# A change to a kernel

A Trainium2 kernel in raw Bass. Each change is traced through the code before it is run; then its result is given, and at the end why.

## The inputs

From the reference program:

~~~python
D_MODEL = 1024
BATCH = 1
SEQ = 512
DEPTH = 1
DEC_BATCH = 8
DEC_SEQ = 1
PAST_LEN = 1024
PAGE_SIZE = 128
LRU_WIDTH = D_MODEL
LRU_BLOCKS = 16
LRU_BLOCK = LRU_WIDTH // LRU_BLOCKS
CONV_W = 4
LRU_C = 8.0
N_HEADS = 16
N_KV = 4
GROUP = N_HEADS // N_KV
HEAD_DIM = 64
WINDOW = 128
NEG_INF = -1e30
N_GROUPS = 4
EXPERTS_PER_GROUP = 8
N_EXPERTS = N_GROUPS * EXPERTS_PER_GROUP
TOP_K = 2
EXPERT_FF = D_MODEL // 2
MOE_BLOCK = 128
ALPHA = (2 * DEPTH) ** 0.25
BETA = (8 * DEPTH) ** -0.25
LN_EPS = 1e-5
SPLITS = (LRU_WIDTH, LRU_WIDTH, N_HEADS * HEAD_DIM, N_KV * HEAD_DIM, N_KV * HEAD_DIM, D_MODEL, D_MODEL)
IN_WIDTH = sum(SPLITS)
kernel_name = "hawk_swa_sink_hiermoe_deepnorm_step"
~~~

The reference program's inputs, by name, type and shape:

~~~text
x_prompt: float32 [1, 512, 1024]
x_sample: float32 [8, 1, 1024]
cache_k: float32 [8, 128, 4, 64]
cache_v: float32 [8, 128, 4, 64]
state_conv: float32 [8, 3, 1024]
state_lru_h: float32 [8, 1024]
w_in: float32 [1024, 5632]
b_in: float32 [5632]
w_conv: float32 [4, 1024]
b_conv: float32 [1024]
w_rg: float32 [16, 64, 64]
b_rg: float32 [16, 64]
w_ig: float32 [16, 64, 64]
b_ig: float32 [16, 64]
lru_lambda: float32 [1024]
sinks: float32 [16]
w_lru_out: float32 [1024, 1024]
w_attn_out: float32 [1024, 1024]
w_o: float32 [1024, 1024]
ln1_g: float32 [1024]
ln1_b: float32 [1024]
w_group: float32 [1024, 4]
b_group: float32 [4]
w_router: float32 [1024, 32]
b_router: float32 [32]
w_gate: float32 [32, 1024, 512]
w_up: float32 [32, 1024, 512]
w_down: float32 [32, 512, 1024]
ln2_g: float32 [1024]
ln2_b: float32 [1024]
~~~

## The kernel

This version passes the check below. Parts that the changes do not touch are left out, as marked.

~~~python
from contextlib import ExitStack
import concourse.bass as bass
from concourse import mybir
F32 = mybir.dt.float32
F32R = mybir.dt.float32r
BF16 = mybir.dt.bfloat16
U32 = mybir.dt.uint32
I32 = mybir.dt.int32
ALU = mybir.AluOpType
ACT = mybir.ActivationFunctionType
AX = mybir.AxisListType
P = 128
D = 1024
KT = D // P
SEQ = 512
NS = 8
T = SEQ + NS
HT = T // 2
TT = 5
ROWS = [P, P, P, P, NS]
CONV = 4
NQ, NKV, GRP, HD, WIN = 16, 4, 4, 64, 128
NB = SEQ // WIN
# ... lines 24 to 33 left out
XPW = 3 + SEQ + NS * CONV
XCW = XPW - 3
XS = SEQ + 3
BODY = 6
# ... lines 38 to 43 stand in the diff
         + [("gl", i) for i in range(4, 8)] + [("lo", i) for i in range(4, 8)]
         + [("ga", i) for i in range(4)] + [("ao", i) for i in range(4)]
         + [("ga", i) for i in range(4, 8)] + [("ao", i) for i in range(4, 8)]
         + [("wo", i) for i in range(8)])
NT = len(TILES)
FIRST = {kind: min(t for t in range(NT) if TILES[t][0] == kind) for kind in dict(TILES)}
W_IN_COL = {"lx": 0, "ly": D, "q": 2 * D, "k": 3 * D, "v": 3 * D + 256, "gl": 3 * D + 512, "ga": 4 * D + 512}
BROW = {"lx": 0, "ly": 8, "q": 16, "k": 24, "v": 26, "gl": 28, "ga": 36}
R_WCONV, R_BCONV, R_BRG, R_BIG, R_LAM, NVEC = 44, 76, 84, 92, 100, 108
LAST = {"lx": "act", "k": "act", "v": "act", "q": "act", "ly": "act", "gl": "act", "ga": "act",
        "lo": "dve", "ao": "dve", "wo": "act"}
AFTER = {}
def _place(t, *steps):
# ... lines 57 to 77 stand in the diff
    STEPS += AFTER.get(_t, [])
def build(nc, A, O):
    ctx = ExitStack()
    with ctx:
        base = 16512
        def at(name, shape, dt, off):
            return nc.alloc_sbuf_tensor_at(name, shape, dt, offset=base + off)
        def sem(name):
            return ctx.enter_context(nc.semaphore(name))
        KB2 = T * 4
        oA, oB, oC, oD = 0, 33280, 67328, 102144
        oE, oF, oG, oH, oI, oJ = 126720, 139136, 147456, 172032, 188416, 204800
# ... lines 90 to 92 left out
        attH = at("attH", [P, 8, T], F32R, oB)
        vT = at("vT", [P, 2, T], F32, oB + 6 * KB2)
        gT = at("gT", [P, 8, XCW], F32, oB + 8 * KB2)
        attL = at("attL", [P, 8, T], F32R, oB + 8 * KB2)
# ... lines 97 to 102 left out
        vec = at("vec", [NVEC, P], F32, oC + 4096 * 5)
        st = at("st", [32, D], F32, oC + 4096 * 6)
        xp = at("xp", [P, 8, XPW], F32, oD)
# ... lines 106 to 111 left out
        vtok = at("vtok", [P, NB, 256], F32, oE + 4 * KB2)
# ... lines 113 to 115 left out
        oc = at("oc", [XPW - SEQ, D], F32, oF)
        qz = at("qz", [P, 16, 32], F32, oF)
# ... lines 118 to 125 stand in the diff
        kwin = at("kwin", [P, 256], F32, oI + 12288)
        snew = at("snew", [NS, 512], F32, oI + 13312)
# ... lines 128 to 135 stand in the diff
        colh = at("colh", [P, 16], F32, oJ + 1984)
        sk8 = at("sk8", [P, NQ], F32, oJ + 2048)
# ... lines 138 to 141 left out
        lam = at("lam", [P, 4, 8], F32, oJ + 2496)
# ... lines 143 to 212 left out
        pair = [ctx.enter_context(nc.psum_tensor(f"ps{n}", [P, 2, 512], F32)) for n in range(4)]
        flat = [p[:, :, :].rearrange("p a b -> p (a b)") for p in pair]
        bank = [pair[n // 2][:, n % 2, :] for n in range(8)]
# ... lines 216 to 219 left out
        s_vec, s_st, s_wg, s_snk, s_snr = sem("vec_loaded"), sem("state_loaded"), sem("gate_w_loaded"), sem("sinks_loaded"), sem("row_sinks_loaded")
# ... lines 221 to 225 left out
        s_vT, s_col = sem("vectors_transposed"), sem("vectors_in_columns")
        s_stT, s_stc = sem("states_transposed"), sem("states_placed")
        s_cf = sem("decay_ready")
        s_lamE = sem("lambda_exp")
        s_lam = sem("lambda_ready")
        s_hi, s_lo = sem("w_hi"), sem("w_lo")
        s_proj = sem("tile_projected")
        s_eva, s_evd = sem("tile_read_by_act"), sem("tile_read_by_dve")
        s_cv = sem("conv_done")
        s_gate = sem("gates_projected")
        s_sig = sem("gates_activated")
# ... lines 237 to 242 left out
        s_ocT, s_ocv, s_ohT, s_ohv = sem("conv_state_T"), sem("conv_state"), sem("h_T"), sem("h_state")
        s_kv_out = sem("kv_stored")
        s_oc_out, s_oh_out = sem("conv_stored"), sem("h_stored")
        s_copy = sem("cache_copied")
        s_ck, s_cv_ld = sem("cache_k_loaded"), sem("cache_v_loaded")
        s_sc, s_ttr, s_nm = sem("scores"), sem("scores_masked"), sem("neg_max")
        s_ex, s_nrm = sem("exps"), sem("probs")
        s_tr, s_pa, s_pd = sem("probs_T"), sem("probs_T_by_act"), sem("probs_T_by_dve")
        s_pv, s_atth, s_attl = sem("attended"), sem("att_hi"), sem("att_lo")
        s_skT, s_ska, s_skd = sem("cache_T"), sem("cache_T_act"), sem("cache_T_dve")
        s_qz, s_ss, s_sm, s_se, s_sn = sem("sample_q"), sem("sample_scores"), sem("sample_max"), sem("sample_exp"), sem("sample_probs")
        s_spT, s_spc, s_spv, s_sah, s_sal = sem("sample_pT"), sem("sample_pT_copied"), sem("sample_pv"), sem("sample_att_hi"), sem("sample_att_lo")
# ... lines 255 to 275 left out
        s_z2, s_sd2, s_y2, s_y3 = sem("ln2_stats"), sem("ln2_root"), sem("ln2_scaled"), sem("y_ready")
        s_yo = [sem(f"y_stored{n}") for n in range(2)]
# ... lines 278 to 284 stand in the diff
        def emptied(t):
# ... lines 286 to 301 stand in the diff
            return ap[:, SEQ + 3:XCW + 3:CONV] if False else ap[:, XS:XCW:CONV]
        NUNIT = len(_UNITS)
        def uses(i, c, r):
# ... lines 305 to 325 stand in the diff
            w_ao = A["w_attn_out"].rearrange("(P a h c) n -> P a c h n", P=2, a=2, h=4)
            w_o = A["w_o"].rearrange("(k p) n -> p k n", p=P)
            def half_chunk(hc):
# ... lines 329 to 340 stand in the diff
                            sp.dma_start(dst[a * HD:(a + 1) * HD, 4 * p2:4 * p2 + 4, :],
                                         w_ao[p2, a, :, :, i * P:i * P + 256]).then_inc(s, 16)
                else:
# ... lines 344 to 353 stand in the diff
                blocks = src.rearrange("(k a) i j -> a i k j", a=2)
                for a in range(2):
                    sp.dma_start(dst[a * HD:(a + 1) * HD, :, a * HD:(a + 1) * HD], blocks[a, :, :, :]).then_inc(s_wg, 16)
            sp.dma_start(sk8[:, :], A["sinks"].rearrange("(a n) -> a n", a=1).to_broadcast([P, NQ])).then_inc(s_snk, 16)
            def chunk(c, e, j):
                n = 3 * j + c
                if c < 2:
                    src = A["w_gate" if c == 0 else "w_up"][bass.ds(e, 1), :, :]
                    src = src.rearrange("e (h p j) f -> p (e h) (j f)", h=2, p=P)
                    dst = slot[n][:, :, :].rearrange("p (h j) f -> p h (j f)", h=2)
                else:
                    src = A["w_down"][bass.ds(e, 1), :, :].rearrange("e (p j) d -> p (e j d)", p=P)
                    dst = slot[n][:, :, :].rearrange("p a b -> p (a b)")
                sp.dma_start(dst, src).then_inc(s_wx[n], 16)
            for hc in range(2, NT // 2):
                half_chunk(hc)
                if hc == 30:
                    sp.wait_ge(s_proj, 56)
                    chunk(0, 0, 0)
                    chunk(1, 0, 0)
                if hc == 32:
                    sp.wait_ge(s_proj, 60)
                    chunk(2, 0, 0)
                    chunk(0, 1, 1)
            sp.wait_ge(s_pv, NUNIT)
            for dst, src in ((lnG, A["ln1_g"]), (lnB, A["ln1_b"])):
                sp.dma_start(dst[:, :], src.rearrange("(a n) -> a n", a=1).to_broadcast([P, D])).then_inc(s_ln, 16)
            sp.wait_ge(s_rec, 8)
            sp.dma_start(wr[:, :, 0:NG], A["w_group"].rearrange("(k p) n -> p k n", p=P)).then_inc(s_ln, 16)
            sp.dma_start(wr[:, :, NG:], A["w_router"].rearrange("(k p) n -> p k n", p=P)).then_inc(s_ln, 16)
            sp.dma_start(rb[:, 0:NG], A["b_group"].rearrange("(a n) -> a n", a=1).to_broadcast([P, NG])).then_inc(s_ln, 16)
            sp.dma_start(rb[:, NG:], A["b_router"].rearrange("(a n) -> a n", a=1).to_broadcast([P, NE])).then_inc(s_ln, 16)
# ... lines 386 to 441 left out
            for n in range(TT):
# ... lines 443 to 446 left out
                dst = O["y_prompt"][0, n * P:(n + 1) * P, :] if n < 4 else O["y_sample"][:, 0, :]
# ... lines 448 to 615 left out
        def _(pe):
            mm = nc.tensor.matmul
            def passes(out_of, hi, lo, rhs_h, rhs_l):
                last = None
                for k in range(KT):
                    for n, (w, x) in enumerate(((hi, rhs_h), (hi, rhs_l), (lo, rhs_h))):
                        for a in range(2):
                            last = mm(out_of[:, a, 0:HT], w[:, k, :], x[:, k, a * HT:(a + 1) * HT],
                                      start=(k == 0 and n == 0), stop=(k == KT - 1 and n == 2))
                return last
            pe.wait_ge(s_cst, 3)
            for n in range(TT):
                r = ROWS[n]
                pe.wait_ge(s_x[n], 16)
                if n >= 2:
                    pe.wait_ge(s_xl, n - 1)
# ... lines 632 to 644 stand in the diff
                if t == 0:
                    pe.wait_ge(s_xl, TT)
                if kind == "lo" and i == 0:
                    pe.wait_ge(s_rec, 8)
                if kind == "ao" and i == 0:
                    pe.wait_ge(s_attl, NUNIT)
# ... lines 651 to 653 left out
                    pe.wait_ge(s_mg, 8)
                pe.wait_ge(s_hi, t + 1)
# ... lines 656 to 662 stand in the diff
                    pe.wait_ge(s_stc, 2)
                    pe.wait_ge(s_col, 1)
                else:
                    pe.wait_ge(s_sig, 3 * i - 1)
# ... lines 667 to 672 left out
            def kv():
                pe.wait_ge(s_sig, 3 * 7 + 2)
                pe.wait_ge(*emptied(11))
# ... lines 676 to 683 left out
            def conv_state():
                pe.wait_ge(s_kvd, 2)
                for k in range(KT):
                    last = nc.tensor.transpose(flat[2][0:XPW - SEQ, k * P:(k + 1) * P], xp[:, k, SEQ:XPW], ident[:, :])
# ... lines 688 to 695 stand in the diff
            def scores(u, par):
                p2, n = _UNITS[u]
                if par == 0:
                    if u == 0:
# ... lines 700 to 708 stand in the diff
                for h in range(GRP):
                    last = mm(pair[2][:, h // 2, (h % 2) * 256 + lo:(h % 2) * 256 + 256], qT[:, 4 * p2 + h, n * P:(n + 1) * P],
                              kz[:, p2, par, (n - 1) * P + lo:(n + 1) * P], start=True, stop=True)
                last.then_inc(s_sc, 1)
            def probs_t(u, par):
                p2, n = _UNITS[u]
                pe.wait_ge(s_nrm, 4 * (2 * u + par + 1))
                m = 2 * u + par
                if m == 0:
                    pe.wait_ge(s_kva, 1)
# ... lines 719 to 724 stand in the diff
                for kt in range(2):
                    if n == 0 and kt == 0:
                        continue
                    for h in range(GRP):
                        to = 6 + (kt if n else h // 2)
                        last = nc.tensor.transpose(bank[to][:, h * P:(h + 1) * P], sS[par][:, h, kt * P:(kt + 1) * P], ident[:, :])
# ... lines 731 to 749 stand in the diff
                    pe.wait_ge(s_skd, 1)
                for b in range(4 * r, 4 * r + 4):
                    for p2 in range(2):
                        last = nc.tensor.transpose(bank[6 + p2][:, (b % 4) * P:(b % 4 + 1) * P], cK[:, b, p2 * P:(p2 + 1) * P], ident[:, :])
                last.then_inc(s_skT, 1)
            def sample_scores():
# ... lines 756 to 758 left out
                pe.wait_ge(s_ohv, 2)
                for m in range(16):
                    last = mm(bank[4][32 * (m % 4):32 * (m % 4) + 32, (m // 4) * P:(m // 4 + 1) * P], qz[:, m, :],
                              kS[:, m % 2, m // 2, :], start=True, stop=True)
# ... lines 763 to 771 stand in the diff
                pe.wait_ge(s_cv_ld, 32)
                for m in range(16):
                    last = mm(bank[6][:, m * 8:(m + 1) * 8], cV[:, m // 2, (m % 2) * P:(m % 2 + 1) * P],
                              pTs[:, m // 4, 32 * (m % 4):32 * (m % 4) + 8], start=True, stop=True)
                last.then_inc(s_spv, 1)
            for step in STEPS:
                what, args = step[0], step[1:]
# ... lines 779 to 918 left out
                    pe.wait_ge(s_ov["h"], i + 1)
                    product_down(bank[5], hT[0], slot[2], s_ov["y"])
# ... lines 921 to 938 stand in the diff
                both = ps[:, :, 0:HT]
                if LAST[kind] == "act":
                    act.wait_ge(s_proj, t + 1)
                if kind in BROW:
                    bias = col[:, BROW[kind] + i:BROW[kind] + i + 1]
                if kind == "lx":
# ... lines 945 to 949 left out
                    sc.activation(xp[:, i, 3 + SEQ + 3:XPW:CONV], ps[:, 1, SEQ - HT:HT], ACT.Identity, bias=bias).then_inc(s_eva, 1)
                elif kind == "k":
# ... lines 952 to 956 left out
                    lo = SEQ - P - HT
                    sc.activation(kl[:, i, :], ps[:, 1, lo:HT], ACT.Identity, bias=bias).then_inc(s_eva, 1)
# ... lines 959 to 964 left out
                elif kind == "ly":
# ... lines 966 to 970 left out
                    sc.activation(y2[:, :], y2[:, :], ACT.Tanh, scale=0.7978845608028654).then_inc(s_yt, 1)
                elif kind in ("gl", "ga"):
# ... lines 973 to 975 left out
                    if kind == "gl" and i == 4:
                        act.wait_ge(*emptied(FIRST["lo"] + 3))
                    if kind == "ga" and i == 0:
                        act.wait_ge(*emptied(FIRST["ga"] - 1))
# ... lines 980 to 982 left out
                    sc.activation(halves(sg[:, i % 4, :]), both, ACT.Tanh, bias=b2, scale=0.5).then_inc(s_eva, 1)
                elif kind == "wo":
                    if i == 0:
                        act.wait_ge(s_mg, 8)
                    sc.activation(halves(mixT[:, i, :]), both, ACT.Copy, scale=0.5).then_inc(s_eva, 1)
            def gate(i):
# ... lines 989 to 993 left out
                sc.activation(aL[:, i, :].rearrange("p (a b) -> p a b", a=2), pair[2][:, :, 0:XCW // 2], ACT.Sigmoid,
                              bias=col[:, R_BRG + i:R_BRG + i + 1]).then_inc(s_sig, 1)
                sc.activation(si[i % 2][:, :].rearrange("p (a b) -> p a b", a=2), pair[3][:, :, 0:XCW // 2], ACT.Sigmoid,
# ... lines 997 to 1005 stand in the diff
                    act.wait_ge(s_om, 2 * (i + 1))
                    sc.activation(hL[:, i, :], hL[:, i, :], ACT.Sqrt).then_inc(s_rt, 1)
            def kv():
                act.wait_ge(s_kvT, 1)
                sc.activation(vtok[:, :, :].rearrange("p n c -> p (n c)"), flat[3], ACT.Copy).then_inc(s_kva, 1)
            def exps(u, par):
                p2, n = _UNITS[u]
                lo = 0 if n else P
                m = 2 * u + par
                act.wait_ge(s_nm, 2 * m + 2)
                for h in range(GRP):
                    sc.activation(sS[par][:, h, lo:256], sS[par][:, h, lo:256], ACT.Exp, bias=nm[:, par, h:h + 1],
                                  accum_out=dn[:, par, h:h + 1]).then_inc(s_ex, 1)
                sc.activation(es[:, par, :], es[:, par, :], ACT.Exp).then_inc(s_ex, 1)
            def probs_t(u, par):
                p2, n = _UNITS[u]
# ... lines 1022 to 1027 stand in the diff
                    sc.activation(pT[:, par, 1, 0:256], bank[6][:, 0:256], ACT.Copy).then_inc(s_pa, 1)
# ... lines 1029 to 1035 stand in the diff
                sc.activation(kS[:, 0, 4 * r:4 * r + 4, :], bank[6].rearrange("p (b w) -> p b w", b=4), ACT.Copy).then_inc(s_ska, 1)
            def sample_exps():
                act.wait_ge(s_sm, 7)
# ... lines 1039 to 1041 left out
                sc.activation(smx[:, 2, :], smx[:, 2, :], ACT.Exp).then_inc(s_se, 1)
            def sample_att():
                act.wait_ge(s_spv, 1)
                o = bank[6][:, 0:P].rearrange("p (b P a h) -> p P a h b", b=NS, P=2, a=2)
                for a in range(2):
                    half = slice(a * HD, (a + 1) * HD)
# ... lines 1048 to 1070 stand in the diff
                elif what == "tr":
                    probs_t(*args)
                elif what == "pv":
                    attend(*args)
# ... lines 1075 to 1083 left out
            def x1_t(n):
# ... lines 1085 to 1088 left out
                sc.activation(x1T[n % 2][:, :, 0:r], flat[2].rearrange("p (k c) -> p k c", k=KT)[:, :, 0:r], ACT.Copy).then_inc(s_x1c, 1)
# ... lines 1090 to 1097 left out
            sc.activation(g20[0][:, :, :], g20[0][:, :, :], ACT.Exp).then_inc(s_re, 1)
            act.wait_ge(s_rd, 2)
            sc.activation(w5[3][:, :], w5[3][:, :], ACT.Exp).then_inc(s_re, 1)
# ... lines 1101 to 1133 left out
            with act.If(n_over > 0):
                with act.Fori(0, NOV) as i:
                    act.wait_ge(s_ov["free"], i + 1)
                    act.wait_ge(s_ov["gu"], i + 1)
                    sc.activation(gu[0][:, :], bank[1], ACT.Copy).then_inc(s_ov["ge"], 1)
# ... lines 1139 to 1141 left out
                    sc.activation(ys[0][:, :], bank[5], ACT.Copy, scale=tabW[:, bass.ds(i + NE, 1)]).then_inc(s_ov["ye"], 1)
# ... lines 1143 to 1146 left out
        def _(dve):
            v = nc.vector
            dc = [0]
            def mark(ins):
                dc[0] += 1
                ins.then_inc(d_c, 1)
                return dc[0]
            def link(ins):
                dve.wait_ge(d_c, mark(ins))
            def split_x(n):
                r = ROWS[n]
# ... lines 1158 to 1164 stand in the diff
            dve.wait_ge(s_cst, 4)
            link(v.tensor_scalar(colh[:, :], col[:, 28:44], 0.5, None, ALU.mult))
            la = col[:, R_LAM:R_LAM + 8]
            link(v.tensor_scalar(lam[:, 2, :], la, -1.0, None, ALU.mult))
# ... lines 1169 to 1182 stand in the diff
            link(v.reciprocal(s_, s_))
            link(v.tensor_tensor(s_, s_, z_, ALU.mult))
# ... lines 1185 to 1189 left out
            link(v.tensor_tensor(p_, p_, s_, ALU.mult))
            link(v.tensor_scalar(lam[:, 2, :], lam[:, 2, :], 0.0, None, ALU.max))
# ... lines 1192 to 1202 stand in the diff
                    dve.wait_ge(s_stc, 2)
                if i >= 2:
# ... lines 1205 to 1209 left out
                for j in range(1, CONV):
                    r = R_WCONV + 8 * j + i
                    ins = v.scalar_tensor_tensor(out=x[:, :], in0=xp[:, i, j:j + XCW], scalar=col[:, r:r + 1], in1=x[:, :],
                                                 op0=ALU.mult, op1=ALU.add)
                    if j < CONV - 1:
                        link(ins)
                ins.then_inc(s_cv, 1)
            def gated(i):
# ... lines 1218 to 1225 stand in the diff
                    v.tensor_tensor(a2[:, :], aL[:, i, :], aL[:, i, :], ALU.mult).then_inc(s_om, 1)
# ... lines 1227 to 1234 stand in the diff
                    v.tensor_tensor_scan(hL[:, i, 0:SEQ], aL[:, i, 0:SEQ], gT[:, i, 0:SEQ], 0.0, ALU.mult, ALU.add).then_inc(s_h, 1)
                    link(v.tensor_tensor(h0[:, i, :], h0[:, i, :], sample_cols(aL[:, i, :]), ALU.mult))
                    v.tensor_tensor(hL[:, i, SEQ:T], h0[:, i, :], sample_cols(gT[:, i, :]), ALU.add).then_inc(s_h, 1)
            def kv():
# ... lines 1239 to 1241 left out
            def conv_state():
                dve.wait_ge(s_ocT, 1)
                for n in range(2):
                    v.tensor_copy(oc[:, n * 512:(n + 1) * 512], pair[2][0:XPW - SEQ, n, :]).then_inc(s_ocv, 1)
            def h_state():
                dve.wait_ge(s_ohT, 1)
                for n in range(2):
                    v.tensor_copy(oh[:, n * 512:(n + 1) * 512], pair[2][0:NS + 1, n, :]).then_inc(s_ohv, 1)
            def masked(u, par):
                p2, n = _UNITS[u]
                lo = 0 if n else P
                m = 2 * u + par
                dve.wait_ge(s_sc, m + 1)
# ... lines 1255 to 1264 stand in the diff
                for h in range(GRP):
                    head = (2 * p2 + par) * GRP + h
                    v.tensor_tensor_reduce(out=sS[par][:, h, lo:256], in0=pair[2][:, h // 2, (h % 2) * 256 + lo:(h % 2) * 256 + 256],
                                           in1=mask[:, lo:256], scale=HD ** -0.5, scalar=sk8[:, head:head + 1],
                                           op0=ALU.add, op1=ALU.max, accum_out=mx[:, par, h:h + 1]).then_inc(s_ttr, 1)
                dve.wait_ge(s_ttr, 4 * (m + 1))
                v.tensor_scalar(nm[:, par, :], mx[:, par, :], -1.0, None, ALU.mult).then_inc(s_nm, 1)
                g = (2 * p2 + par) * GRP
                v.tensor_tensor(es[:, par, :], sk8[:, g:g + GRP], mx[:, par, :], ALU.subtract).then_inc(s_nm, 1)
            def normal(u, par):
                p2, n = _UNITS[u]
                lo = 0 if n else P
                m = 2 * u + par
                dve.wait_ge(s_ex, 5 * (m + 1))
                link(v.tensor_tensor(dn[:, par, :], dn[:, par, :], es[:, par, :], ALU.add))
                link(v.reciprocal(dn[:, par, :], dn[:, par, :]))
                for h in range(GRP):
                    v.tensor_scalar(sS[par][:, h, lo:256], sS[par][:, h, lo:256], dn[:, par, h:h + 1], None, ALU.mult).then_inc(s_nrm, 1)
# ... lines 1283 to 1290 stand in the diff
                    v.tensor_copy(pT[:, par, 1, 256:512], bank[7][:, 256:512]).then_inc(s_pd, 1)
            def attend(u):
                p2, n = _UNITS[u]
# ... lines 1294 to 1300 stand in the diff
                v.tensor_copy(kS[:, 1, 4 * r:4 * r + 4, :], bank[7].rearrange("p (b w) -> p b w", b=4)).then_inc(s_skd, 1)
                if r == 1:
                    dve.wait_ge(s_ska, 2)
                    dve.wait_ge(s_skd, 2)
                    for p2 in range(2):
                        for a in range(2):
                            half = slice(a * HD, (a + 1) * HD)
                            v.tensor_copy(kS[half, p2, :, 0], kz[half, p2, a, SEQ:T]).then_inc(s_skd, 1)
                    dve.wait_ge(s_qz, 1)
                    dve.wait_ge(*emptied(FIRST["q"] + 7))
                    q4 = qz[:, :, :].rearrange("p (b P) (z a h) -> p P z a h b", P=2, a=2, h=4)
                    for p2 in range(2):
                        for a in range(2):
                            half = slice(a * HD, (a + 1) * HD)
                            v.tensor_copy(q4[half, p2, 0, a, :, :], qT[half, 4 * p2:4 * p2 + 4, SEQ:T]).then_inc(s_qz, 1)
# ... lines 1316 to 1322 stand in the diff
                v.tensor_reduce(smx[:, 0, :], sSm[:, :, :], AX.X, ALU.max).then_inc(s_sm, 1)
                dve.wait_ge(s_sm, 2)
                v.tensor_scalar(smx[:, 0, :], smx[:, 0, :], sks[:, 0:1], None, ALU.max).then_inc(s_sm, 1)
                dve.wait_ge(s_sm, 3)
                v.tensor_scalar(smx[:, 1, :], smx[:, 0, :], -1.0, None, ALU.mult).then_inc(s_sm, 1)
                dve.wait_ge(s_sm, 4)
                v.tensor_scalar(smx[:, 2, :], smx[:, 1, :], sks[:, 0:1], None, ALU.add).then_inc(s_sm, 1)
                link(v.tensor_copy(smx[:, 3, :], smx[:, 0, :]))
                v.tensor_copy(mx[:, 0, :], smx[:, 0, :]).then_inc(s_sm, 1)
                v.tensor_copy(mx[:, 1, :], smx[:, 0, :]).then_inc(s_sm, 1)
            def sample_normal():
                dve.wait_ge(s_se, 5)
                link(v.tensor_tensor(smx[:, 3, :], smx[:, 3, :], smx[:, 2, :], ALU.add))
                link(v.reciprocal(smx[:, 3, :], smx[:, 3, :]))
# ... lines 1337 to 1343 stand in the diff
                for a in range(2):
                    half = slice(a * HD, (a + 1) * HD)
                    for p2 in range(2):
                        ins = v.tensor_tensor(attL[half, 4 * p2:4 * p2 + 4, SEQ:T], o[half, p2, a, :, :],
                                              attH[half, 4 * p2:4 * p2 + 4, SEQ:T].bitcast(F32), ALU.subtract)
                    ins.then_inc(s_sal, 1)
            def read_tile(t):
                kind, i = TILES[t]
                if kind == "ly":
                    dve.wait_ge(*emptied(t))
# ... lines 1354 to 1362 left out
                    v.tensor_tensor(recL[:, i, 0:T], yb[:, :], recH[:, i, 0:T].bitcast(F32), ALU.subtract).then_inc(s_rec, 1)
                elif kind == "lo":
                    dve.wait_ge(s_proj, t + 1)
                    dve.wait_ge(*emptied(FIRST["gl"] + i if i < 4 else FIRST["gl"] + 8 + i - 4))
                    if i == 0:
                        dve.wait_ge(s_spv, 1)
                    v.scalar_tensor_tensor(out=halves(m1[:, i, :]), in0=halves(sg[:, i % 4, :]), scalar=1.0,
                                           in1=pair[t % 2][:, :, 0:HT], op0=ALU.add, op1=ALU.mult).then_inc(s_evd, 1)
                elif kind == "ao":
                    dve.wait_ge(s_proj, t + 1)
                    dve.wait_ge(*emptied(FIRST["ga"] + i if i < 4 else FIRST["ga"] + 8 + i - 4))
                    v.scalar_tensor_tensor(out=halves(sg[:, i % 4, :]), in0=halves(sg[:, i % 4, :]), scalar=1.0,
                                           in1=pair[t % 2][:, :, 0:HT], op0=ALU.add, op1=ALU.mult).then_inc(s_evd, 1)
                    dve.wait_ge(*emptied(t))
# ... lines 1377 to 1404 stand in the diff
                    h_state()
                elif what == "sc":
                    masked(*args)
# ... lines 1408 to 1430 left out
            def stats1(n):
# ... lines 1432 to 1434 left out
                if n == 0:
                    dve.wait_ge(s_proj, NT)
# ... lines 1437 to 1604 left out
_INS = ["x_prompt", "x_sample", "cache_k", "cache_v", "state_conv", "state_lru_h", "w_in", "b_in", "w_conv", "b_conv",
# ... lines 1606 to 1612 left out
def kernel(**inputs):
# ... lines 1614 to 1618 left out
    ins = {name: nc.dram_tensor("in_" + name, arrays["in_" + name].shape, F32, kind="ExternalInput").ap() for name in _INS}
# ... lines 1620 to 1623 left out
~~~

## The check

Each version is built for the chip and then run in the instruction-level simulator with its race detector on. The run must end, and the outputs must be finite and agree with the reference within bounds. A version can fail by a data race, a semaphore race, a deadlock, NaN or inf, wrong values, a read of memory that it has not written, or a refusal by the build. The simulator fills memory that was never written with NaN and refuses most reads of bytes that still belong to an earlier tile.

## Change 1, to the kernel above

~~~diff
--- before.py
+++ after.py
@@ -38,6 +38,7 @@
 E_LOOP, E_TAIL = 4, 28
 RING = 9
 SLOT = 16384
+AHEAD = 3
 TILES = ([("lx", i) for i in range(8)] + [("k", i) for i in range(2)] + [("v", i) for i in range(2)]
          + [("q", i) for i in range(8)] + [("ly", i) for i in range(8)]
          + [("gl", i) for i in range(4)] + [("lo", i) for i in range(4)]
@@ -57,21 +58,26 @@
     AFTER.setdefault(t, []).extend(steps)
 for _i in range(8):
     _place(_i + 1, ("gate", _i))
-_place(11, ("kv",), ("oc",))
+_place(9, ("exp", 0))
+_place(10, ("exp", 4), ("sq", 0))
+_place(11, ("sq", 4))
+_place(12, ("root",), ("kv",))
+_place(13, ("oc",), ("scan", 0))
+_place(14, ("scan", 4))
 _UNITS = [(p, n) for p in range(2) for n in range(NB)]
-def _unit(u, t):
-    _place(t, ("sc", u, 0))
-    _place(t + 1, ("sc", u, 1), ("nrm", u, 0), ("tr", u, 0))
-    _place(t + 2, ("nrm", u, 1), ("tr", u, 1), ("pv", u))
-_unit(0, 17)
-_place(19, ("oh",))
-_place(20, ("sk", 0), ("sk", 1))
-_place(21, ("ss",))
-_place(22, ("st",), ("sp",))
-for _u in range(1, 8):
-    _unit(_u, 23 + 3 * (_u - 1))
-_place(9, ("lru",))
-_place(14, ("lru_scan",))
+for _u in range(8):
+    _t = 16 if _u == 0 else 21 + 3 * _u
+    _place(_t, ("sc", _u, 0))
+    _place(_t + 1, ("sc", _u, 1), ("nrm", _u, 0))
+    _place(_t + 2, ("nrm", _u, 1), ("tr", _u, 0))
+    _place(_t + 3, ("tr", _u, 1))
+    _place(_t + 4, ("pv", _u))
+_place(20, ("oh",))
+_place(21, ("sk", 0))
+_place(22, ("sk", 1))
+_place(23, ("ss",))
+_place(24, ("st",))
+_place(25, ("sp",))
 STEPS = []
 for _t in range(NT):
     STEPS.append(("tile", _t))
@@ -118,8 +124,8 @@
         oh = at("oh", [NS + 1, D], F32, oF + 4096)
         sg = at("sg", [P, 4, T], F32, oF)
         raw = [at(f"raw{n}", [P, KT, 256], F32, oG + 8192 * n) for n in range(3)]
-        wh = [at(f"wh{n}", [P, KT, P], F32R, oH + 8192 * n) for n in range(2)]
-        wl = [at(f"wl{n}", [P, KT, P], F32R, oH + 8192 * n + 4096) for n in range(2)]
+        rawL = [at(f"rawL{n}", [P, KT, 256], F32R, oG + 8192 * n) for n in range(3)]
+        wh = [at(f"wh{n}", [P, KT, P], F32R, oH + 4096 * n) for n in range(AHEAD + 1)]
         xc = [at(f"xc{n}", [P, XCW], F32, oI + 2176 * n) for n in range(2)]
         si = [at(f"si{n}", [P, XCW], F32, oI + 4352 + 2176 * n) for n in range(2)]
         a2 = at("a2", [P, XCW], F32, oI + 8704)
@@ -128,8 +134,8 @@
         kl = at("kl", [P, 2, P + NS], F32, oI + 10880)
         sS = [at(f"sS{n}", [P, 4, 256], F32, oI + 4096 * n) for n in range(2)]
         pT = at("pT", [P, 2, 2, 512], F32, oI + 8192)
-        sSm = at("sSm", [P, 4, P], F32, oI)
-        pTs = at("pTs", [P, 4, P], F32, oI + 2048)
+        sSm = at("sSm", [P, 4, P], F32, oI + 8192)
+        pTs = at("pTs", [P, 4, P], F32, oI + 10240)
         ident = at("ident", [P, P], F32, oJ)
         mask = at("mask", [P, 256], F32, oJ + 512)
         col = at("col", [P, NVEC], F32, oJ + 1536)
@@ -278,7 +284,7 @@
         d_c, p_c = sem("dve_order"), sem("pool_order")
         block = ctx.enter_context(nc.Block())
         def dmas(hc):
-            return {"q": 2, "ao": 4}.get(TILES[2 * hc][0], 1)
+            return {"q": 4, "ao": 4}.get(TILES[2 * hc][0], 1)
         def raw_full(t):
             hc = t // 2
             return s_raw[hc % 3], 16 * sum(dmas(n) for n in range(hc % 3, hc + 1, 3))
@@ -286,16 +292,10 @@
             who = LAST[TILES[t][0]]
             n = sum(LAST[TILES[m][0]] == who for m in range(t + 1))
             return (s_eva if who == "act" else s_evd), n
-        def wcol(t):
-            kind, i = TILES[t]
-            r = raw[(t // 2) % 3]
-            if kind == "q":
-                return r[:, :, :].rearrange("p k (a m c) -> p k a m c", a=2, m=2)[:, :, :, i % 2, :]
-            return r[:, :, (i % 2) * P:(i % 2 + 1) * P]
-        def wdst(buf, t):
-            if TILES[t][0] == "q":
-                return buf[:, :, :].rearrange("p k (a c) -> p k a c", a=2)
-            return buf[:, :, :]
+        def wcol(t, buf):
+            return buf[(t // 2) % 3][:, :, (t % 2) * P:(t % 2 + 1) * P]
+        def whi(t):
+            return wh[t % (AHEAD + 1)][:, :, :]
         def halves(ap):
             return ap.rearrange("p (a b) -> p a b", a=2)
         def sample_cols(ap):
@@ -305,21 +305,7 @@
             return i * (BODY // r) + c // r + 1
         @block.sync
         def _(sp):
-            b_rows = A["b_in"].rearrange("(r c) -> r c", c=P)
             sp.dma_start(xrow[0][:, :], A["x_prompt"][0, 0:P, :]).then_inc(s_x[0], 16)
-            sp.dma_start(vec[0:16, :], b_rows[0:16, :]).then_inc(s_vec, 16)
-            bq = A["b_in"][2 * D:3 * D].rearrange("(P a h c) -> P a h c", P=2, a=2, h=4)
-            for p2 in range(2):
-                for a in range(2):
-                    sp.dma_start(vec[16 + 4 * p2:20 + 4 * p2, a * HD:(a + 1) * HD], bq[p2, a, :, :]).then_inc(s_vec, 16)
-            sp.dma_start(vec[24:44, :], b_rows[24:44, :]).then_inc(s_vec, 16)
-            sp.dma_start(vec[R_WCONV:R_BCONV, :], A["w_conv"].rearrange("j (k c) -> (j k) c", c=P)).then_inc(s_vec, 16)
-            sp.dma_start(vec[R_BCONV:R_BRG, :], A["b_conv"].rearrange("(k c) -> k c", c=P)).then_inc(s_vec, 16)
-            sp.dma_start(vec[R_BRG:R_BIG, :], A["b_rg"].rearrange("(k a) c -> k (a c)", a=2)).then_inc(s_vec, 16)
-            sp.dma_start(vec[R_BIG:R_LAM, :], A["b_ig"].rearrange("(k a) c -> k (a c)", a=2)).then_inc(s_vec, 16)
-            sp.dma_start(vec[R_LAM:NVEC, :], A["lru_lambda"].rearrange("(k c) -> k c", c=P)).then_inc(s_vec, 16)
-            sp.dma_start(st[0:24, :], A["state_conv"].rearrange("b j d -> (b j) d")).then_inc(s_st, 16)
-            sp.dma_start(st[24:32, :], A["state_lru_h"]).then_inc(s_st, 16)
             w_in = A["w_in"].rearrange("(k p) n -> p k n", p=P)
             w_q = A["w_in"][:, 2 * D:3 * D].rearrange("(k p) (P a m) -> p k P a m", p=P, P=2, a=2)
             w_lo = A["w_lru_out"].rearrange("(k p) n -> p k n", p=P)
@@ -329,12 +315,13 @@
                 kind, i = TILES[2 * hc]
                 dst, s = raw[hc % 3], s_raw[hc % 3]
                 if hc >= 3:
-                    sp.wait_ge(s_hi, 2 * (hc - 3) + 2)
-                    sp.wait_ge(s_lo, 2 * (hc - 3) + 2)
+                    sp.wait_ge(s_proj, 2 * (hc - 3) + 2)
                 if kind == "q":
                     p2, m = i // 4, (i % 4) // 2
                     for a in range(2):
-                        sp.dma_start(dst[:, :, a * P:(a + 1) * P], w_q[:, :, p2, a, m * P:(m + 1) * P]).then_inc(s, 16)
+                        for h in range(2):
+                            sp.dma_start(dst[:, :, h * P + a * HD:h * P + (a + 1) * HD],
+                                         w_q[:, :, p2, a, m * P + h * HD:m * P + (h + 1) * HD]).then_inc(s, 16)
                 elif kind == "ao":
                     for p2 in range(2):
                         for a in range(2):
@@ -344,10 +331,10 @@
                     w = {"lo": w_lo, "wo": w_o}.get(kind, w_in)
                     c = W_IN_COL.get(kind, 0) + i * P
                     sp.dma_start(dst[:, :, :], w[:, :, c:c + 256]).then_inc(s, 16)
-            half_chunk(0)
             for n in range(1, 4):
                 sp.dma_start(xrow[n][:, :], A["x_prompt"][0, n * P:(n + 1) * P, :]).then_inc(s_x[n], 16)
             sp.dma_start(xrow[4][0:NS, :], A["x_sample"][:, 0, :]).then_inc(s_x[4], 16)
+            half_chunk(0)
             half_chunk(1)
             sp.wait_ge(s_cst, 2)
             for dst, src in ((wrg, A["w_rg"]), (wig, A["w_ig"])):
@@ -632,13 +619,12 @@
                 for k in range(KT):
                     last = nc.tensor.transpose(flat[n % 2][:, k * P:k * P + r], xrow[n][0:r, k * P:(k + 1) * P], ident[0:r, 0:r])
                 last.then_inc(s_xT, 1)
-                if n == 0:
-                    pe.wait_ge(s_vec, 16 * 11)
-                    nc.tensor.transpose(bank[4][:, 0:NVEC], vec[:, :], ident[0:NVEC, 0:NVEC]).then_inc(s_vT, 1)
-                    pe.wait_ge(s_st, 32)
-                    for k in range(KT):
-                        last = nc.tensor.transpose(bank[5][:, k * 32:(k + 1) * 32], st[:, k * P:(k + 1) * P], ident[0:32, 0:32])
-                    last.then_inc(s_stT, 1)
+            pe.wait_ge(s_vec, 16 * 11)
+            nc.tensor.transpose(bank[4][:, 0:NVEC], vec[:, :], ident[0:NVEC, 0:NVEC]).then_inc(s_vT, 1)
+            pe.wait_ge(s_st, 32)
+            for k in range(KT):
+                last = nc.tensor.transpose(bank[5][:, k * 32:(k + 1) * 32], st[:, k * P:(k + 1) * P], ident[0:32, 0:32])
+            last.then_inc(s_stT, 1)
             def tile(t):
                 kind, i = TILES[t]
                 rhs_h, rhs_l = {"lo": (recH, recL), "ao": (attH, attL), "wo": (mgH, mgL)}.get(kind, (xTh, xTl))
@@ -656,7 +642,7 @@
                 pe.wait_ge(s_lo, t + 1)
                 if t >= 2:
                     pe.wait_ge(*emptied(t - 2))
-                passes(pair[t % 2], wh[t % 2], wl[t % 2], rhs_h, rhs_l).then_inc(s_proj, 1)
+                passes(pair[t % 2], wh[t % (AHEAD + 1)], wcol(t, rawL), rhs_h, rhs_l).then_inc(s_proj, 1)
             def gate(i):
                 if i == 0:
                     pe.wait_ge(s_wg, 64)
@@ -688,8 +674,7 @@
                 last.then_inc(s_ocT, 1)
             def h_state():
                 pe.wait_ge(s_h, 16)
-                pe.wait_ge(s_atth, 1)
-                pe.wait_ge(s_attl, 1)
+                pe.wait_ge(s_ttr, 8)
                 for k in range(KT):
                     last = nc.tensor.transpose(flat[2][0:NS + 1, k * P:(k + 1) * P], hL[:, k, SEQ - 1:T], ident[:, :])
                 last.then_inc(s_ohT, 1)
@@ -700,9 +685,9 @@
                         pe.wait_ge(s_ocv, 2)
                     elif u == 1:
                         pe.wait_ge(s_ohv, 2)
+                        pe.wait_ge(s_sm, 1)
                     else:
-                        pe.wait_ge(s_atth, u)
-                        pe.wait_ge(s_attl, u)
+                        pe.wait_ge(s_ttr, 4 * 2 * u)
                 else:
                     pe.wait_ge(s_ttr, 4 * (2 * u + 1))
                 lo = 0 if n else P
@@ -719,6 +704,9 @@
                 elif m == 2:
                     pe.wait_ge(s_sah, 2)
                     pe.wait_ge(s_sal, 2)
+                    pe.wait_ge(s_spc, 1)
+                if u >= 1 and par == 0:
+                    pe.wait_ge(s_attl, u)
                 if m >= 1:
                     pe.wait_ge(s_pa, m)
                     pe.wait_ge(s_pd, m)
@@ -731,19 +719,18 @@
                 last.then_inc(s_tr, 1)
             def attend(u):
                 p2, n = _UNITS[u]
-                pe.wait_ge(s_ttr, 4 * (2 * u + 2))
                 pe.wait_ge(s_pa, 2 * u + 2)
                 pe.wait_ge(s_pd, 2 * u + 2)
                 kts = (1,) if n == 0 else (0, 1)
                 for kt in kts:
                     for par in range(2):
-                        last = mm(bank[4][par * HD:(par + 1) * HD, :], vtok[:, n - 1 + kt, (2 * p2 + par) * HD:(2 * p2 + par + 1) * HD],
+                        last = mm(bank[6][par * HD:(par + 1) * HD, :], vtok[:, n - 1 + kt, (2 * p2 + par) * HD:(2 * p2 + par + 1) * HD],
                                   pT[:, par, kt, :], start=(kt == kts[0]), stop=(kt == 1))
                 last.then_inc(s_pv, 1)
             def cache_t(r):
                 if r == 0:
                     pe.wait_ge(s_ck, 16)
-                    pe.wait_ge(s_pa, 2)
+                    pe.wait_ge(s_attl, 1)
                     pe.wait_ge(s_pd, 2)
                 else:
                     pe.wait_ge(s_ska, 1)
@@ -763,9 +750,8 @@
                 last.then_inc(s_ss, 1)
             def sample_t():
                 pe.wait_ge(s_sn, 4)
-                pe.wait_ge(s_ohv, 2)
                 for m in range(4):
-                    last = nc.tensor.transpose(bank[5][:, m * P:(m + 1) * P], sSm[:, m, :], ident[:, :])
+                    last = nc.tensor.transpose(bank[7][:, m * P:(m + 1) * P], sSm[:, m, :], ident[:, :])
                 last.then_inc(s_spT, 1)
             def sample_pv():
                 pe.wait_ge(s_spc, 1)
@@ -921,18 +907,30 @@
         @block.scalar
         def _(act):
             sc = nc.scalar
+            b_rows = A["b_in"].rearrange("(r c) -> r c", c=P)
+            act.dma_start(vec[0:16, :], b_rows[0:16, :]).then_inc(s_vec, 16)
+            bq = A["b_in"][2 * D:3 * D].rearrange("(P a h c) -> P a h c", P=2, a=2, h=4)
+            for p2 in range(2):
+                for a in range(2):
+                    act.dma_start(vec[16 + 4 * p2:20 + 4 * p2, a * HD:(a + 1) * HD], bq[p2, a, :, :]).then_inc(s_vec, 16)
+            act.dma_start(vec[24:44, :], b_rows[24:44, :]).then_inc(s_vec, 16)
+            act.dma_start(vec[R_WCONV:R_BCONV, :], A["w_conv"].rearrange("j (k c) -> (j k) c", c=P)).then_inc(s_vec, 16)
+            act.dma_start(vec[R_BCONV:R_BRG, :], A["b_conv"].rearrange("(k c) -> k c", c=P)).then_inc(s_vec, 16)
+            act.dma_start(vec[R_BRG:R_BIG, :], A["b_rg"].rearrange("(k a) c -> k (a c)", a=2)).then_inc(s_vec, 16)
+            act.dma_start(vec[R_BIG:R_LAM, :], A["b_ig"].rearrange("(k a) c -> k (a c)", a=2)).then_inc(s_vec, 16)
+            act.dma_start(vec[R_LAM:NVEC, :], A["lru_lambda"].rearrange("(k c) -> k c", c=P)).then_inc(s_vec, 16)
+            act.dma_start(st[0:24, :], A["state_conv"].rearrange("b j d -> (b j) d")).then_inc(s_st, 16)
+            act.dma_start(st[24:32, :], A["state_lru_h"]).then_inc(s_st, 16)
             for n in range(TT):
                 r = ROWS[n]
                 act.wait_ge(s_xT, n + 1)
                 sc.activation(xTh[:, :, n * P:n * P + r], flat[n % 2].rearrange("p (k c) -> p k c", k=KT)[:, :, 0:r],
                               ACT.Copy).then_inc(s_xh, 1)
-            act.wait_ge(s_lam, 1)
-            sc.activation(lam[:, 1, :], lam[:, 0, :], ACT.Exp, scale=-1.0).then_inc(s_lamE, 1)
             def w_hi(t):
                 act.wait_ge(*raw_full(t))
-                if t >= 2:
-                    act.wait_ge(s_proj, t - 1)
-                sc.activation(wdst(wh[t % 2], t), wcol(t), ACT.Copy).then_inc(s_hi, 1)
+                if t > AHEAD:
+                    act.wait_ge(s_proj, t - AHEAD)
+                sc.activation(whi(t), wcol(t, raw), ACT.Copy).then_inc(s_hi, 1)
             def read_tile(t):
                 kind, i = TILES[t]
                 ps = pair[t % 2]
@@ -997,9 +995,9 @@
                               bias=col[:, R_BIG + i:R_BIG + i + 1]).then_inc(s_sig, 1)
                 act.wait_ge(s_sig, 3 * i + 1)
                 sc.activation(hL[:, i, :], aL[:, i, :], ACT.Tanh, scale=ncf[:, i:i + 1]).then_inc(s_sig, 1)
-            def decay():
-                act.wait_ge(s_sig, 24)
-                for i in range(8):
+            def decay(first):
+                for i in range(first, first + 4):
+                    act.wait_ge(s_sig, 3 * (i + 1))
                     sc.activation(aL[:, i, :], aL[:, i, :], ACT.Exp, scale=cf[:, i:i + 1]).then_inc(s_a, 1)
             def root():
                 for i in range(8):
@@ -1022,6 +1020,8 @@
                 act.wait_ge(s_tr, 2 * u + par + 1)
                 if u >= 1:
                     act.wait_ge(s_pv, u)
+                if u == 1:
+                    act.wait_ge(s_spv, 1)
                 if n:
                     sc.activation(pT[:, par, 0, :], bank[6], ACT.Copy).then_inc(s_pa, 1)
                 else:
@@ -1029,7 +1029,7 @@
             def attend(u):
                 p2, n = _UNITS[u]
                 act.wait_ge(s_pv, u + 1)
-                sc.activation(attH[:, 4 * p2:4 * p2 + 4, n * P:(n + 1) * P], bank[4].rearrange("p (h q) -> p h q", h=4),
+                sc.activation(attH[:, 4 * p2:4 * p2 + 4, n * P:(n + 1) * P], bank[6].rearrange("p (h q) -> p h q", h=4),
                               ACT.Copy).then_inc(s_atth, 1)
             def cache_t(r):
                 act.wait_ge(s_skT, r + 1)
@@ -1048,23 +1048,25 @@
                     for p2 in range(2):
                         ins = sc.activation(attH[half, 4 * p2:4 * p2 + 4, SEQ:T], o[half, p2, a, :, :], ACT.Copy)
                     ins.then_inc(s_sah, 1)
-            w_hi(0)
+            for t in range(AHEAD):
+                w_hi(t)
+            act.wait_ge(s_lam, 1)
+            sc.activation(lam[:, 1, :], lam[:, 0, :], ACT.Exp, scale=-1.0).then_inc(s_lamE, 1)
             for step in STEPS:
                 what, args = step[0], step[1:]
                 if what == "tile":
                     t = args[0]
-                    if t + 1 < NT:
-                        w_hi(t + 1)
+                    if t + AHEAD < NT:
+                        w_hi(t + AHEAD)
                     if LAST[TILES[t][0]] == "act":
                         read_tile(t)
                 elif what == "gate":
                     gate(*args)
-                elif what == "lru":
-                    decay()
-                elif what == "lru_scan":
-                    pass
+                elif what == "exp":
+                    decay(*args)
+                elif what == "root":
+                    root()
                 elif what == "kv":
-                    root()
                     kv()
                 elif what == "sc":
                     exps(*args)
@@ -1158,7 +1160,13 @@
                 dve.wait_ge(s_xh, n + 1)
                 v.tensor_tensor(xTl[:, :, n * P:n * P + r], flat[n % 2].rearrange("p (k c) -> p k c", k=KT)[:, :, 0:r],
                                 xTh[:, :, n * P:n * P + r].bitcast(F32), ALU.subtract).then_inc(s_xl, 1)
-            split_x(0)
+            def w_lo(t):
+                dve.wait_ge(s_hi, t + 1)
+                v.tensor_tensor(wcol(t, rawL), wcol(t, raw), whi(t).bitcast(F32), ALU.subtract).then_inc(s_lo, 1)
+            for n in range(TT):
+                split_x(n)
+            for t in range(2):
+                w_lo(t)
             dve.wait_ge(s_vT, 1)
             v.tensor_copy(col[:, :], bank[4][:, 0:NVEC]).then_inc(s_col, 1)
             dve.wait_ge(s_col, 1)
@@ -1169,14 +1177,10 @@
             v.tensor_tensor(lam[:, 0, :], lam[:, 2, :], la, ALU.max).then_inc(s_lam, 1)
             dve.wait_ge(s_stT, 1)
             stp = bank[5][:, 0:256].rearrange("p (k r) -> p k r", k=KT)
-            for b in range(1):
-                for j in range(3):
-                    ins = v.tensor_copy(xp[:, :, 3 + SEQ + j:XPW:CONV], stp[:, :, j:24:3])
+            for j in range(3):
+                ins = v.tensor_copy(xp[:, :, 3 + SEQ + j:XPW:CONV], stp[:, :, j:24:3])
             ins.then_inc(s_stc, 1)
             v.tensor_copy(h0[:, :, :], stp[:, :, 24:32]).then_inc(s_stc, 1)
-            split_x(1)
-            for n in range(2, TT):
-                split_x(n)
             dve.wait_ge(s_lamE, 1)
             z_, s_, q_, p_ = lam[:, 1, :], lam[:, 0, :], lam[:, 3, :], cf[:, :]
             link(v.tensor_scalar(s_, z_, 2.0, None, ALU.add))
@@ -1192,11 +1196,6 @@
             link(v.scalar_tensor_tensor(out=q_, in0=p_, scalar=2.0, in1=lam[:, 2, :], op0=ALU.mult, op1=ALU.add))
             link(v.tensor_scalar(cf[:, :], q_, -8.0, None, ALU.mult))
             v.tensor_scalar(ncf[:, :], q_, 8.0, None, ALU.mult).then_inc(s_cf, 1)
-            def w_lo(t):
-                dve.wait_ge(s_hi, t + 1)
-                if t >= 2:
-                    dve.wait_ge(s_proj, t - 1)
-                v.tensor_tensor(wdst(wl[t % 2], t), wcol(t), wdst(wh[t % 2], t).bitcast(F32), ALU.subtract).then_inc(s_lo, 1)
             def conv(i):
                 dve.wait_ge(*emptied(i))
                 if i == 0:
@@ -1218,8 +1217,8 @@
                 dve.wait_ge(s_cv, i + 1)
                 dve.wait_ge(s_sig, 3 * i + 2)
                 v.tensor_tensor(gT[:, i, :], si[i % 2][:, :], xc[i % 2][:, :], ALU.mult).then_inc(s_gx, 1)
-            def decay():
-                for i in range(8):
+            def square(first):
+                for i in range(first, first + 4):
                     dve.wait_ge(s_a, i + 1)
                     if i:
                         dve.wait_ge(s_om, 2 * i)
@@ -1227,8 +1226,8 @@
                     dve.wait_ge(s_om, 2 * i + 1)
                     v.scalar_tensor_tensor(out=hL[:, i, :], in0=a2[:, :], scalar=1.0, in1=hL[:, i, :],
                                            op0=ALU.add, op1=ALU.mult).then_inc(s_om, 1)
-            def scan():
-                for i in range(8):
+            def scan(first):
+                for i in range(first, first + 4):
                     dve.wait_ge(s_rt, i + 1)
                     dve.wait_ge(s_gx, 8)
                     link(v.tensor_tensor(gT[:, i, :], gT[:, i, :], hL[:, i, :], ALU.mult))
@@ -1255,10 +1254,6 @@
                 if m == 0:
                     dve.wait_ge(s_snk, 16)
                     dve.wait_ge(s_cst, 6)
-                    dve.wait_ge(s_kv_out, 64)
-                    dve.wait_ge(s_cv_ld, 32)
-                if m == 2:
-                    dve.wait_ge(s_spv, 1)
                 if m >= 2:
                     dve.wait_ge(s_tr, m - 1)
                     dve.wait_ge(s_nrm, 4 * (m - 1))
@@ -1283,8 +1278,13 @@
             def probs_t(u, par):
                 p2, n = _UNITS[u]
                 dve.wait_ge(s_tr, 2 * u + par + 1)
-                if u >= 1:
+                if u == 0:
+                    dve.wait_ge(s_kv_out, 64)
+                    dve.wait_ge(s_cv_ld, 32)
+                else:
                     dve.wait_ge(s_pv, u)
+                if u == 1:
+                    dve.wait_ge(s_spv, 1)
                 if n:
                     v.tensor_copy(pT[:, par, 1, :], bank[7]).then_inc(s_pd, 1)
                 else:
@@ -1294,7 +1294,7 @@
                 dve.wait_ge(s_atth, u + 1)
                 if u == 0:
                     dve.wait_ge(s_h, 16)
-                v.tensor_tensor(attL[:, 4 * p2:4 * p2 + 4, n * P:(n + 1) * P], bank[4].rearrange("p (h q) -> p h q", h=4),
+                v.tensor_tensor(attL[:, 4 * p2:4 * p2 + 4, n * P:(n + 1) * P], bank[6].rearrange("p (h q) -> p h q", h=4),
                                 attH[:, 4 * p2:4 * p2 + 4, n * P:(n + 1) * P].bitcast(F32), ALU.subtract).then_inc(s_attl, 1)
             def cache_t(r):
                 dve.wait_ge(s_skT, r + 1)
@@ -1316,7 +1316,7 @@
             def sample_max():
                 dve.wait_ge(s_ss, 1)
                 dve.wait_ge(s_snr, 64)
-                dve.wait_ge(s_tr, 2)
+                dve.wait_ge(s_pv, 1)
                 s4 = bank[4].rearrange("p (m w) -> p m w", m=4)
                 v.tensor_scalar(sSm[:, :, :], s4, HD ** -0.5, None, ALU.mult).then_inc(s_sm, 1)
                 dve.wait_ge(s_sm, 1)
@@ -1337,7 +1337,7 @@
                 for m in range(4):
                     v.tensor_scalar(sSm[:, m, :], sSm[:, m, :], smx[:, 3, m:m + 1], None, ALU.mult).then_inc(s_sn, 1)
                 dve.wait_ge(s_spT, 1)
-                v.tensor_copy(pTs[:, :, :].rearrange("p a b -> p (a b)"), bank[5]).then_inc(s_spc, 1)
+                v.tensor_copy(pTs[:, :, :].rearrange("p a b -> p (a b)"), bank[7]).then_inc(s_spc, 1)
             def sample_att():
                 dve.wait_ge(s_sah, 2)
                 o = bank[6][:, 0:P].rearrange("p (b P a h) -> p P a h b", b=NS, P=2, a=2)
@@ -1377,28 +1377,27 @@
                     link(v.tensor_tensor(sg[:, i % 4, :], sg[:, i % 4, :], m1[:, i, :], ALU.add))
                     link(v.tensor_copy(mgH[:, i, :], sg[:, i % 4, :]))
                     v.tensor_tensor(mgL[:, i, 0:T], sg[:, i % 4, :], mgH[:, i, :].bitcast(F32), ALU.subtract).then_inc(s_mg, 1)
-            w_lo(0)
+            for t in range(2, AHEAD):
+                w_lo(t)
             for step in STEPS:
                 what, args = step[0], step[1:]
                 if what == "tile":
                     t = args[0]
-                    if t + 1 < NT:
-                        w_lo(t + 1)
+                    if t + AHEAD < NT:
+                        w_lo(t + AHEAD)
                     kind, i = TILES[t]
                     if kind == "lx":
                         conv(i)
                     if kind in ("ly", "lo", "ao"):
                         read_tile(t)
-                    if kind == "lo":
-                        pass
                 elif what == "gate":
                     gated(*args)
-                elif what == "lru":
-                    decay()
+                elif what == "sq":
+                    square(*args)
                 elif what == "kv":
                     kv()
-                elif what == "lru_scan":
-                    scan()
+                elif what == "scan":
+                    scan(*args)
                 elif what == "oc":
                     conv_state()
                 elif what == "oh":
~~~

### Trace

1. Hunks in order.
- `AHEAD = 3`, and a new step table: exp/sq/root/scan split, units over five slots, `oh` 19→20, `kv` 11→12, `oc` 11→13.
- `wl` goes. `rawL` aliases `raw` as F32R, and `wh` has four 4096-byte slots at oH.
- `sSm` and `pTs` move to oI+8192 and oI+10240.
- q chunks take 4 DMAs; `wcol` and `whi` replace `wcol`/`wdst`.
- Vector and state loads move to the scalar queue, and refills wait on `s_proj` only.
- The PE transposes vec and st after all x tiles.
- `h_state` and `scores` wait on `s_ttr`; `attend` uses bank 6, `sample_t` bank 7.
- The ACT and DVE prologues, the split decay/square/scan, and the moved `s_kv_out`, `s_cv_ld` and `s_spv` waits.

2. Space. oH is 172032; 4·4096 = 16384 ends at oI = 188416. `rawL` covers exactly the 3·8192 bytes of `raw`. `sSm` ends at oI+10240, `pTs` at oI+12288. All fit.

3. q columns. The old tile i read a·128 + (i%2)·64. The new DMA puts `m * P + h * HD` at `h * P + a * HD`, and the tile reads `(t % 2) * P`. Kinds start at t = 0, 8, 10, 12, 20, 28, 32, 36, 40, 44 and so on, all even, with even first i, so t%2 = i%2. `dmas` gives 4, matching the four issues. Same weights.

4. Can a refill overtake a reader of `raw`? Chunk 3 waits `s_proj` ≥ 2. Tile 1 on the PE waits `s_hi` ≥ 2 and `s_lo` ≥ 2 first, so the ACT read and the in-place DVE subtract are complete. Chunk 33 waits for 62, the same way. The shared `s_raw` never has two chunks in flight, because of that wait.

5. `wh`. `w_hi(4)` reuses slot 0 and waits `s_proj` ≥ 1, tile 0 done. `w_hi(67)` waits for 64, tile 63 done. Tile t also waited for `w_lo(t)`, which closes the DVE reader.

6. Start-up cycle? ACT does five x copies, `w_hi(0..2)`, then waits `s_lam`. Chunks 0 and 1 are issued without waits. DVE does five splits, `w_lo(0)`, `w_lo(1)`, then `s_vT`; the PE reaches that transpose needing only `s_xl` up to 3. `s_lamE` follows `s_lam`; `w_lo(2)` comes later, and PE tile 2 simply waits. At step t ACT waits `s_proj` ≥ t, that is tile t−1, which needs earlier work only. No cycle.

7. Decay. ACT exp(0) at step 9 and exp(4) at 10 wait `s_sig` ≥ 3(i+1). DVE sq(0) at 10 and sq(4) at 11 wait `s_a`. ACT root at 12 waits `s_om` up to 16; scans at 13 and 14 wait `s_rt`. Each is fed from an earlier or equal step. kv at 12 feeds oc at 13: PE tile 13 needs eviction of tile 11, already done, so even an unseen wait for `s_ocT` in the q eviction would not close a cycle.

8. Is pT written over `snew` (oI+13312..15360) before its store ends? ACT `probs_t(0,1)` writes oI+14336..15360 and has no `s_kv_out` wait. It waits `s_tr` ≥ 2; the PE for m=1 waits `s_pd` ≥ 1; that increment is DVE's (0,0) copy, which waited `s_kv_out` 64 and `s_cv_ld` 32. Ordered through the chain. ACT (0,0) writes oI+10240..11264, over `a2` and `kl`; `a2`'s last DVE user precedes `s_nrm`, and `kl`'s window is used by earlier kv work.

9. Banks 4 and 5. sc(0,1) waits `s_ttr` 4, oh waits 8, and `ss` waits `s_ohv` 2. sc(1,0) at step 24 waits `s_ohv` 2 and `s_sm` 1, the read of bank 4. sc(2,0) waits `s_ttr` 16; sc(7,0) waits 56. Every previous masked read is complete.

10. Banks 6 and 7. pv(0) waits `s_pa`, `s_pd` 2. cache_t(0) waits `s_attl` 1, which follows `s_atth`. `sample_t` writes bank 7 after `s_sn` 4, later on DVE than the kS copies. tr(1,0) waits `s_sah`, `s_sal` 2, `s_spc` 1, `s_attl` 1. tr(2,0) at 29 waits `s_attl` 2, so pv(1)'s bank is drained. ACT and DVE read bank 6 in sequence through `s_atth`. The Trainium skill on PSUM asks for guards by bank × quadrant; these are that. The two par matmuls of pv start in different quadrants, so neither `first_mm` clears the other's bits.

11. `sSm` lies on pT[0,0] and `pTs` on pT[0,1]. `sample_max` waits `s_pv` 1, and both engines at u=1 wait `s_spv` 1. Closed both ways.

12. `mx`: `sample_max` ends with copies to `mx`, then masked(1,0) writes `mx[:,0]` at step 24. Between them `w_lo(27)` waits `s_hi` 28. If ACT runs `sample_exps` at its `ss` step, its `act.wait_ge(s_sm, 7)` precedes `w_hi(27)`; that dispatch is partly left out.

13. sS reuse. masked m=4 at step 27 waits `s_tr` 3 (step 26) and `s_nrm` 12; m=5 at 28 waits `s_tr` 4, with tr(1,1) placed before sc(2,0) at 27. Step 24 runs sc(1,0), then st; step 25 runs sc(1,1), nrm, then sp. PE, ACT and DVE share this list, so no crossing. Unit 7 ends at 46, before `ao` at 48.

14. `oh` now follows tile 20. The PE reads `hL[:, k, SEQ - 1:T]`, while DVE's read_tile(20) writes `recH` and `recL` before DVE reaches `h_state`. If `recL` lies over `hL`, the old order through DVE's `s_ohT` wait is gone, and a printed wait does not replace it. The address of `recL` and the lines between `emptied(t)` and the `recL` write are left out. A wait on `s_ohT` there would be met, since PE oh needs only `s_ttr` 8, `s_h` 16 and pv(0). A wait on `s_ohv` there would hang DVE. The printed lines decide neither.

15. Scalar-queue loads: HWDGE, plain copies, 11 increments of 16 against `s_vec` 16·11 (1+4+1+5 = 11), and 2 for `s_st`. Legal.

16. Weighing. No printed line gives a fault. The riskiest new access is ACT's pT write over `snew`, closed by `pe.wait_ge(s_pd, m)` behind DVE's `s_kv_out` wait. The residual doubt is the `hL` read of step 14, which would show as a data race. The forecast is that the version passes.

Verdict before the run: it passes the check (chance of passing: 64 in 100).

### Result

The version failed with a data race.

~~~text
RaceCondition: Single-core race (core 0)
READ(qT_51) without proper synchronization with prior op WRITE(qT_51) which is Activation instruction #115, but this READ is only synchronized with Activation instructions through #113.
Prior Instruction I-6140 : ACT Activation wait:S[tile_projected]>=16 out=[dt.float32@qT_51_set+1560:[[4160, 128], [1, 520]]] in=[dt.float32@ps1_set:[[1024, 128], [512, 2], [1, 260]], dt.float32@col_108_set+19:[[108, 128], [1, 1]], 1, 0] func=ActivationFunctionType.Identity  update:S[tile_read_by_act]++1
Current Instruction I-2059 :  PE Matmult out=[dt.float32@ps2_set+896:[[1024, 128], [1, 128]]] in=[dt.float32@kz_74_set:[[2080, 128], [1, 128]], dt.float32@qT_51_set+1560:[[4160, 128], [1, 128]]] start_tensor_calc=True stop_tensor_calc=True tile_size=(128, 128) tile_position=(0, 0)  update:S[scores]++1
~~~

## Trying a fix

The PE `scores` matmul reads `qT_51` at +1560 = 3·520, which is `qT[:, 3, 0:128]` for unit 0. ACT writes it in q tile 12+3 = 15, the write waiting `tile_projected` 16. PE tile 16 waits only `emptied(14)`; tile 17 waits `emptied(15)`. The change moved `("sc", 0, 0)` from slot 17 to 16, ahead of that wait, and `s_ocv` does not cover tile 15. The repair must supply `emptied(15)`, which is `s_eva` 16; waiting in `scores` keeps the new slot. Unit 4 at slot 33 is clear of tile 19. The same loss of order likely holds for `oh`: moved from 19 to 20, its PE reads of `hL` no longer precede `read_tile(20)`, whose `recL` may share those bytes. Slot 19 restores that order.

~~~diff
--- before.py
+++ after.py
@@ -73,5 +73,5 @@
     _place(_t + 3, ("tr", _u, 1))
     _place(_t + 4, ("pv", _u))
-_place(20, ("oh",))
+_place(19, ("oh",))
 _place(21, ("sk", 0))
 _place(22, ("sk", 1))
@@ -684,4 +684,5 @@
                     if u == 0:
                         pe.wait_ge(s_ocv, 2)
+                        pe.wait_ge(*emptied(FIRST["q"] + 3))
                     elif u == 1:
                         pe.wait_ge(s_ohv, 2)
~~~

Tiles 0 to 15 are all read by ACT, so the wait asks for `s_eva` 16, which ACT gives at step 15 without needing `scores`. No cycle forms. At slot 19 `oh` follows `("tr", 0, 1)`, needs `s_ttr` 8 from slot 17 and `s_h` 16 from slot 14, and uses banks 4 and 5 only. No space changes. A further fault in left-out lines that the first race hid is the main risk, so passing is likely but not sure. Chance of passing: 77 in 100.

The patched version passed the check.

The pass confirms that `pe.wait_ge(*emptied(FIRST["q"] + 3))` cures the `qT` race; the patched version was not run on a chip. Moving `("oh",)` back to slot 19 rests on a guess at left-out lines, so the `hL` race is not proven and the order may be more than needed. It gives up the change's slot 20 for `oh`, after tile 20.

## Why change 1 failed

The deciding rule, from the Trainium skill's architecture page, is that the engines run in parallel and only semaphores order them. Before the change these lines were protected by the wait for PSUM in tile 17, which happened to cover the eviction into `qT` as well. A chip is exposed too: nothing there holds the read back, though the 48 matmuls of tile 16 may often hide it (not run).

The trace in hindsight. No step visited the SBUF input of `scores`. Step 9 took `sc` only as a user of PSUM: "Every previous masked read is complete" follows `pair[2]` and never asks who writes `qT[:, 4 * p2 + h, ...]`. Step 13 checks reuse of `sS` and likewise skips that operand. Step 1 noted "units over five slots" but not that unit 0 starts a tile earlier.

The eviction that writes `qT` is in left-out lines, but `dve.wait_ge(*emptied(FIRST["q"] + 7))` before the copies out of `qT` points to the q tiles as its producers. With that, the printed code was enough to raise the fault: the order of `TILES`, the slot of `("sc", 0, 0)` and `pe.wait_ge(*emptied(t - 2))`. Step 7 even used the fact that PE's waits lag by two tiles ("PE tile 13 needs eviction of tile 11"), without turning it on this read.

Step 16's "No printed line gives a fault" is therefore false. The doubt of step 14 about `hL` stays open: the failing run stopped at another read, and the patched version moves `oh`, so neither run settles it. The counts of steps 4, 9 and 15 hold on recount: chunk 33 waiting for 62, 56 for unit 7, and 11 vector loads.

To carry over. When a step table moves a consumer earlier, find the producer of each SBUF operand and compare it with the waits that the consumer's engine has passed by then, here PE's `emptied(t - 2)`; freeing its PSUM output is a separate question.
